# Layer with SSD scan, windowed attention and product-key expert feed-forward

A Trainium2 kernel in raw Bass, and a series of changes to it. Each change is traced through the code, then its result is given.

The kernel runs one layer over 512 tokens in four chunks of 128: input projections, an SSD scan, windowed attention, an output projection, and a feed-forward that picks 16 experts for each of 8 heads per chunk. PE does the projections, transposes and most of the expert sums in eight PSUM banks, DVE the reductions, top-k searches and dot products, ACT the table functions and copies, and Pool some elementwise steps, the gate diagonals and the indirect gathers. SBUF is reused by hand: expert rows land in eleven buffers of `rows` laid over regions that earlier phases used. Every hand-over between engines is a counted semaphore, so a buffer or bank changes owner only where a `wait_ge` covers its last access. The last 29 heads run in a loop in which PE also spreads the norm weights and transposes the next chunk between groups of experts.

## The inputs

The reference program's inputs, by name, type and shape:

~~~text
x: float32 [1, 512, 1024]
norm_mix: float32 [1, 1024]
w_in: float32 [1, 1024, 2312]
conv_w: float32 [1, 4, 1024]
conv_b: float32 [1, 1024]
dt_bias: float32 [1, 8]
a_log: float32 [1, 8]
d_skip: float32 [1, 8]
ssd_norm_w: float32 [1, 512]
attn_sinks: float32 [1, 8]
w_out: float32 [1, 1024, 1024]
rel_bias: float32 [32, 8]
norm_ffn: float32 [1, 1024]
w_query: float32 [1, 1024, 2048]
sub_keys1: float32 [1, 128, 128]
sub_keys2: float32 [1, 128, 128]
expert_down: float32 [1, 16384, 1024]
expert_up: float32 [1, 16384, 1024]
norm_final: float32 [1024]
~~~

## The kernel

This version passes the check below. Parts that the changes do not touch are left out, as marked.

~~~python
import itertools
import math
from contextlib import ExitStack
import numpy as np
import concourse.bass as bass
from concourse import mybir
ALU = mybir.AluOpType
ACT = mybir.ActivationFunctionType
AX = mybir.AxisListType
F32 = mybir.dt.float32
I32 = mybir.dt.int32
U32 = mybir.dt.uint32
P = 128
D = 1024
KT = D // P
SEQ = 512
NT = SEQ // P
HEADS, KV_HEADS, HD = 8, 2, 64
WINDOW = 128
N_BUCKETS, MAX_DISTANCE = 32, 128
SH, SP, SN, SG = 8, 64, 128, 2
SR = SH // SG
CONV = 4
XBC = SH * SP + 2 * SG * SN
NXB = XBC // P
PH, NK, TOPK = 8, 128, 16
SLOTS = PH * TOPK
NS = 4 * SLOTS
NQ = 4 * PH
EPS = 1e-6
NEG = -1e30
LOWEST = -3.0e38
LW = 3 * P
RING = 5
VW = P + SH
S_VD = NXB
S_K = NXB + 1
S_Q = NXB + 2
STEPS = NXB + 6
NBLK = NXB + 9
HEAD_ORDER = (0, 1, 4, 5, 2, 3, 6, 7)
RING_E = 10
WIDER = 60
OUT_HEADS = 3
SHARE = 4
def steps_through(n):
    return n + 1 if n < NXB else n + 2
def ring_slot(n):
    return n % RING if n <= NXB + 4 else (3, 0, 1, 2)[n - NXB - 5]
LAST_IN_RING = [max((i for i in range(n) if ring_slot(i) == ring_slot(n)), default=None) for n in range(NBLK)]
LOADS_IN_RING = [1 + sum(ring_slot(i) == ring_slot(n) for i in range(n)) for n in range(NBLK)]
def by_dve(s):
    return s < OUT_HEADS * TOPK and s % SHARE == SHARE - 1
DVE_DONE = list(itertools.accumulate(int(by_dve(s)) for s in range(NS)))
PE_DONE = [s + 1 - DVE_DONE[s] for s in range(NS)]
ROW_OF = [s % RING_E if s < WIDER else (s - WIDER - 1) % (RING_E + 1) for s in range(NS)]
LAST_USER = [max((u for u in range(s - RING_E - 1, s) if u >= 0 and ROW_OF[u] == ROW_OF[s]), default=None) for s in range(NS)]
TIMES_USED = [sum(ROW_OF[u] == ROW_OF[s] for u in range(s + 1)) for s in range(NS)]
GROUPS = []
# ... lines 60 to 62 left out
N_BEFORE = {s0: i for i, (s0, _) in enumerate(itertools.chain(*GROUPS))}
GROUP_OF = [i for i, (_, _n) in enumerate(itertools.chain(*GROUPS)) for _ in range(_n)]
def layer(nc, x, x_t, w_in_blocks, w_vd, norm_mix, conv_w, conv_b, dt_bias, a_log, d_skip, ssd_norm_w, sinks, w_out,
          rel_bias, bucket_line, norm_ffn, w_query, keys1_t, keys2_t, experts_du, norm_cols, out):
    line_dram = nc.dram_tensor("line_scratch", (P, HEADS * LW), F32, kind="Internal").ap()
    with ExitStack() as ctx:
        def sb(name, shape, dt=F32):
            return ctx.enter_context(nc.sbuf_tensor(name, shape, dt))
        SEMS = {}
        def sem(name):
            if name not in SEMS:
                SEMS[name] = ctx.enter_context(nc.semaphore(name))
            return SEMS[name]
# ... lines 76 to 79 left out
        def slot(i, n=1, of=arena):
            return of[:, i * D:(i + n) * D]
        xnT = slot(0, 4).rearrange("p (t k c) -> p t k c", t=NT, k=KT)
        ring = slot(4, RING).rearrange("p (s k c) -> p s k c", s=RING, k=KT)
        PAD = CONV - 1
# ... lines 85 to 101 left out
        prob = slot(2, 2, arena2).rearrange("p (h k) -> p h k", h=HEADS)
        probT = slot(2, 2, arena2).rearrange("p (b c) -> p b c", b=4)
        early = slot(2, 1, arena2)
        cw = early[:, 64:96].rearrange("p (w j) -> p w j", w=CONV)
        cb = early[:, 96:104]
        line = arena2[0:HEADS, 3 * D:3 * D + LW]
        buckets = arena[0:N_BUCKETS + 1, 18 * D:18 * D + LW]
        r_diag = slot(4, 1, arena2)[:, 0:SEQ].rearrange("p (t c) -> p t c", t=NT)
        r_all = slot(4, 1, arena2)[:, SEQ:2 * SEQ]
        w_home = {q: slot(i, 2, of) for q, i, of in
                  ((0, 0, wide), (1, 2, wide), (2, 0, arena), (3, 2, arena), (5, 6, wide), (6, 8, wide), (7, 10, wide))}
        w_head = [home.rearrange("p (j k c) -> p k j c", k=KT, j=2) for home in w_home.values()]
        w_head.insert(4, slot(14, 4).rearrange("p (b k c) -> p k b c", b=NT, k=KT)[:, :, 0::3, :])
        wo = slot(4, 8, wide).rearrange("p (k c) -> p k c", k=KT)
        yb = slot(12, 2, wide).rearrange("p (c d) -> p c d", c=NT)
        rows = [slot(14, 2, wide), slot(4, 2), slot(6, 2), slot(9, 2), slot(12, 2, wide), slot(0, 2, arena2),
                slot(2, 2, arena2), slot(20, 2), slot(22, 2), slot(11, 2), slot(15, 2)]
        xn2 = [slot(13), slot(5, 1, wide)]
        xn2T = slot(18).rearrange("p (k t) -> p k t", k=KT)
        diag_early = xconv[:, 3]
        diag_late = slot(19).rearrange("p (s c) -> p s c", s=8)
        early_w = slot(14, 1, wide)
        w_late = slot(4, 1, wide)
        w_late_k = w_late.rearrange("p (k c) -> p k c", k=KT)
        def diag(s):
            return (diag_early if s < TOPK else diag_late)[:, s % 8, :]
        one = slot(8)
        sums = one[:, 0:256]
        pval = one[:, 256:288].rearrange("p (s k) -> p s k", s=2)
        pidx = one[:, 288:320].bitcast(U32).rearrange("p (s k) -> p s k", s=2)
        pidf = one[:, 320:352].rearrange("p (s k) -> p s k", s=2)
        tval = one[:, 352:368]
# ... lines 134 to 164 left out
        ps = [ctx.enter_context(nc.psum_tensor(f"ps{i}", [P, 512], F32)) for i in range(8)]
        B_XS, B_BC, B_SEG, B_OFF, B_ACUM, B_ATT, B_SUM = 2, 3, (4, 5), 4, 5, (6, 7), 6
        MIX_BANKS = [(0, 1), (3, 3), (3, 3), (3, 3)]
        XT_BANKS = [(1, 1), (0, 2), (0, 2), (0, 2)]
# ... lines 169 to 180 left out
        acum_neg = sm[:, 0:4, :].rearrange("p i c -> p (i c)")
        def late_weight(q):
            t, r = divmod(q, PH)
            return (2 * t + (r == 6)) if t + 1 < NT and r in (3, 6) else None
# ... lines 185 to 195 left out
        LOADS = {}
        @block.sync
        def _(sp):
# ... lines 199 to 216 left out
            for n in range(2, NBLK):
# ... lines 218 to 231 left out
                if n == 7:
                    sp.wait_ge(sem("line_done"), 1)
                    spread = bass.AP(line_dram.tensor, 0, [[LW, HEADS], [HEADS * LW, P], [1, LW]])
                    sp.dma_start(spread, line.unsqueeze(1).to_broadcast([HEADS, P, LW])).then_inc(sem("line_out"), 16)
                if n == 11:
                    sp.wait_ge(sem("line_out"), 16)
                    skew = bass.AP(line_dram.tensor, P - 1, [[HEADS * LW - 1, P], [LW, HEADS], [1, 2 * P]])
                    sp.dma_start(bias, skew).then_inc(sem("bias_in"), 16)
                    sp.dma_start(wo, w_out.rearrange("(k p) c -> p k c", p=P)).then_inc(sem("wo_in"), 16)
                if n == 12:
                    sp.dma_start(early_w, norm_ffn.to_broadcast([P, D])).then_inc(sem("early_w_in"), 16)
                if n == 14:
                    for q in range(2):
                        sp.dma_start(w_home[q], w_query[q]
                                     ).then_inc(sem(f"wq_in{q}"), 16)
            sp.wait_ge(sem("z_ps"), NT)
            for q in (2, 3):
                sp.dma_start(w_home[q], w_query[q]).then_inc(sem(f"wq_in{q}"), 16)
            sp.wait_ge(sem("wo_half"), 4)
            sp.wait_ge(sem("row_free"), PE_DONE[TOPK - 1])
            for j in range(2):
                sp.dma_start(slot(14 + 3 * j), w_query[4][:, j * D:(j + 1) * D]
                             ).then_inc(sem("wq_in4"), 16)
            sp.wait_ge(sem("wo_half"), 2 * NT)
            for q in range(5, PH):
                sp.dma_start(w_home[q], w_query[q]
                             ).then_inc(sem(f"wq_in{q}"), 16)
            for t in range(NT):
                for b in range(2):
                    sp.wait_ge(sem("final_ready"), 2 * t + b + 1)
                    half = slice(512 * b, 512 * b + 512)
                    sp.dma_start(out[0, t * P:(t + 1) * P, half], xn2[t % 2][:, half]).then_inc(sem(f"stored{t}"), 16)
            for t in range(NT):
                sp.wait_ge(sem(f"stored{t}"), 32)
        @block.gpsimd
        def _(gp):
# ... lines 268 to 286 left out
                gp.wait_ge(sem("state_ready"), c)
                link(gp, g.tensor_tensor(heads(state[:]), heads(state[:]), per_head(dec[:, 2, c * SH:(c + 1) * SH]), ALU.mult),
                     "state_dec", n)
            def add_off(c):
                gp.wait_ge(sem("off_read"), c)
                link(gp, g.tensor_tensor(yb[:, c, :], yb[:, c, :], y2, ALU.add), "y_off", n)
            def gate(c):
                gp.wait_ge(sem("diag_read"), c + 1)
                gp.wait_ge(sem("z_taken"), c + 1)
                link(gp, g.tensor_tensor(yb[:, c, :], yb[:, c, :], zs[c], ALU.mult), "gated", n)
            def gather(s):
                q, i = divmod(s, TOPK)
                b = ROW_OF[s]
                if i == 0:
                    gp.wait_ge(sem("routed"), q + 1)
                if s in (1, 2):
                    gp.wait_ge(sem("z_ps"), NT)
                elif s == 3:
                    gp.wait_ge(sem("y_ps"), NT)
                    gp.wait_ge(sem("off_read"), NT - 1)
                elif s == 4:
                    gp.wait_ge(sem("mixS_ready"), NT)
                elif s == 5:
                    gp.wait_ge(sem("score_sb"), 4 * NT)
                elif s == 6:
                    gp.wait_ge(sem("pv_ps"), NT)
                elif s == 7:
                    gp.wait_ge(sem("score_ps"), 2 * NT)
                elif s == 8:
                    gp.wait_ge(sem("pv_ps"), NT)
                elif s == 9:
                    gp.wait_ge(sem("mixS_ps"), NT)
                    gp.wait_ge(sem("mixA_ps"), NT)
                user = LAST_USER[s]
                if s == WIDER:
                    gp.wait_ge(sem("wo_half"), 2 * NT)
                elif user is not None:
                    if by_dve(user):
                        gp.wait_ge(sem("row_added"), DVE_DONE[user])
                    else:
                        gp.wait_ge(sem("row_free"), PE_DONE[user])
                gp.indirect_dma_start(rows[b], None, experts_du, bass.IndirectOffsetOnAxis(
                    ap=idx[:, (q // PH) % 2, q % PH * TOPK + i:q % PH * TOPK + i + 1], axis=0)
                    ).then_inc(sem(f"row{b}"), 16)
            def gate_diagonal(s):
                q, i = divmod(s, TOPK)
                if i == 0:
                    gp.wait_ge(sem("gates_ready"), q - OUT_HEADS + 1)
                gp.wait_ge(sem("row_free"), PE_DONE[s - 8])
                g.tensor_scalar(diag(s), ident[:], eg[:, q % 2, i:i + 1], None, ALU.mult
# ... lines 337 to 350 left out
            add_off(3)
            gather(3)
            gate(3)
            gather(7)
            gather(1)
            gather(5)
            gather(4)
            gather(8)
            gather(6)
            gather(10)
            gather(9)
            gather(11)
            gather(12)
            gather(13)
            gather(14)
            gather(16)
            gather(15)
            gather(17)
            gather(18)
            gather(19)
            for s in range(20, NS):
                gather(s)
                if s - 2 >= OUT_HEADS * TOPK:
                    gate_diagonal(s - 2)
            gate_diagonal(NS - 2)
            gate_diagonal(NS - 1)
        @block.scalar
        def _(act):
            n = {}
            def copy(o, i, name, func=ACT.Copy, **kw):
                link(act, nc.scalar.activation(o, i, func, **kw), name, n)
            for t in range(NT):
# ... lines 383 to 414 left out
            def gates_z(t):
                act.wait_ge(sem("z_ps"), t + 1)
                act.wait_ge(sem("rz_ready"), 1)
                copy(zs[t], ps[z_bank(t)][:], "z_tanh", ACT.Tanh, scale=rz[:, 0, t:t + 1])
            def ssd_start(c):
                act.wait_ge(sem("nat_ps"), c + 1)
                if c:
                    act.wait_ge(sem("xdt"), c)
                    act.wait_ge(sem("y_skip"), c)
                    act.wait_ge(sem("state_ps"), c)
                    if c > 1:
                        act.wait_ge(sem("y_off"), c - 1)
                copy(xs, ps[B_XS][:], "nat_sb")
                if c == NT - 1:
                    return
                act.wait_ge(sem("cb_ready"), c + 1)
                copy(bnat, ps[B_BC][:, 0:256], "nat_sb")
            def ssd_decay(c):
                for g in range(SG):
                    act.wait_ge(sem("seg_sb"), SG * c + g + 1)
                    for r in range(SR):
                        hh = c * SH + SR * g + r
                        one_head = decay[:, g, r * P:(r + 1) * P]
                        nc.scalar.activation(one_head, one_head, ACT.Exp, bias=acum_neg[:, hh:hh + 1]
                                             ).then_inc(sem("seg_exp"), 1)
            def softmax(c, part):
                if part == 0:
                    act.wait_ge(sem("neg_max"), c + 1)
# ... lines 443 to 455 left out
            def squared_y(c):
                act.wait_ge(sem("gated"), c + 1)
                if c:
                    act.wait_ge(sem("mixS_ps"), c)
                copy(mix_s, yb[:, c, :], "sq_y", ACT.Square, accum_out=sm[:, 5, 0:1])
            def mixed(c, part):
                act.wait_ge(sem(("mixA_ps", "mixS_ps")[part]), c + 1)
                copy(mixT[c][:, 4 * part:4 * part + 4, :], ps[MIX_BANKS[c][part]][:].rearrange("p (k t) -> p k t", k=4),
                     "mixT_sb")
            def squared_half(b):
                act.wait_ge(sem("h_mixed"), b + 1)
                copy(one[:, 512 * b:512 * b + 512], h[:, 0, 512 * b:512 * b + 512], "sq_h", ACT.Square,
                     accum_out=ss[:, 4 * b:4 * b + 1] if b else ss[:, 0:1])
            def squared(t):
                if t == 1:
                    act.wait_ge(sem("wo_half"), 2 * NT)
                else:
                    act.wait_ge(sem(f"stored{t - 2}"), 32)
                act.wait_ge(sem("h_mixed"), 2 * t + 2)
                copy(xn2[t % 2], h[:, t, :], "sq_h", ACT.Square, accum_out=ss[:, 4 + t:5 + t])
            def transposed(t, b):
# ... lines 477 to 490 left out
            def group(s0, n_slots):
                part = slice(s0 % 16, s0 % 16 + n_slots)
                act.wait_ge(sem("dots"), s0 + n_slots)
                nc.scalar.activation(gel[:, part], pre[:, part], ACT.Gelu).then_inc(sem("gelu"), 1)
                act.wait_ge(sem("act_ready"), N_BEFORE[s0] + 1)
# ... lines 496 to 522 left out
            def late_group(s0, n_slots):
                part = slice(s0 % 16, s0 % 16 + n_slots)
                act.wait_ge(sem("dots"), s0 + n_slots)
                nc.scalar.activation(gel[:, part], pre[:, part], ACT.Gelu).then_inc(sem("gelu"), 1)
                act.wait_ge(sem("gelu"), N_BEFORE[s0] + 1)
                for s in range(s0, s0 + n_slots):
                    act.wait_ge(sem("gate_diag"), s - OUT_HEADS * TOPK + 1)
                    nc.scalar.activation(diag(s), diag(s), ACT.Copy, scale=gel[:, s % 16:s % 16 + 1]
                                         ).then_inc(sem("diag"), 1)
# ... lines 532 to 534 left out
                act.wait_ge(sem("acc_half"), t + 1)
                copy(xn2[t % 2][:, 0:512], acc(t, 0)[:], "fin_sq", ACT.Square, accum_out=ss[:, 12:13])
                act.wait_ge(sem("row_free"), PE_DONE[SLOTS * (t + 1) - 1])
                copy(xn2[t % 2][:, 512:], acc(t, 1)[:], "fin_sq", ACT.Square, accum_out=ss[:, 13:14])
                if t == NT - 1:
                    act.wait_ge(sem("mean_sq"), 1)
                    nc.scalar.activation(ss[:, 14:15], ss[:, 14:15], ACT.Sqrt, scale=1.0 / D).then_inc(sem("fin_root"), 1)
            dt_exps()
            values()
            decay_exps()
            ssd_start(0)
            ssd_decay(0)
            ssd_decay(1)
            ssd_start(1)
            softmax(0, 0)
            gates_z(0)
            softmax(0, 1)
            turned(0, 0)
            turned(0, 1)
            squared_y(0)
            turned(0, 2)
            turned(0, 3)
            mixed(0, 1)
            mixed(0, 0)
            ssd_start(2)
            squared_half(0)
            softmax(1, 0)
            ssd_decay(2)
            turned(1, 0)
            gates_z(1)
            softmax(1, 1)
            squared_half(1)
# ... lines 567 to 650 left out
        def _(dve):
# ... lines 652 to 703 left out
            def time_steps():
# ... lines 705 to 720 left out
                TERMS = 9
# ... lines 722 to 750 left out
            def ssd_segments(c):
                for g in range(SG):
                    dve.wait_ge(sem("seg_ps"), SG * c + g + 1)
                    by_head = dec[:, 0, c * SH + SR * g:c * SH + SR * (g + 1)].unsqueeze(2).to_broadcast([P, SR, P])
                    v.tensor_tensor(decay[:, g].rearrange("p (r l) -> p r l", r=SR),
                                    ps[B_SEG[g]][:].rearrange("p (r l) -> p r l", r=SR), by_head, ALU.min
                                    ).then_inc(sem("seg_sb"), 1)
# ... lines 758 to 763 left out
            def ssd_state(c):
                if c:
                    dve.wait_ge(sem("off_ps"), c)
                    dve.wait_ge(sem("y_skip"), c + 1)
                    go(v.tensor_tensor(heads(y2), heads(ps[B_OFF][:]), per_head(dec[:, 1, c * SH:(c + 1) * SH]), ALU.mult), "off_read")
                    if c == NT - 1:
                        return
                    dve.wait_ge(sem("state_ps"), c + 1)
                    dve.wait_ge(sem("state_dec"), c)
                    go(v.tensor_tensor(state[:], state[:], ps[B_BC][:], ALU.add), "state_ready")
                else:
                    dve.wait_ge(sem("state_ps"), 1)
                    go(v.tensor_copy(state[:], ps[B_BC][:]), "state_ready")
            def ssd_diagonal(c):
                dve.wait_ge(sem("y_ps"), c + 1)
                dve.wait_ge(sem("y_skip"), c + 1)
                if c:
                    dve.wait_ge(sem("y_off"), c)
                go(v.tensor_tensor(yb[:, c, :], yb[:, c, :], ps[B_XS][:], ALU.add), "diag_read")
# ... lines 783 to 807 left out
            def attended(c):
                dve.wait_ge(sem("prob_exp"), 9 * c + 9)
                go(v.tensor_tensor(sm[:, 11, :], sm[:, 8, :], sm[:, 9, :], ALU.add))
                go(v.reciprocal(sm[:, 11, :], sm[:, 11, :]))
                dve.wait_ge(sem("pv_ps"), c + 1)
                if c:
                    dve.wait_ge(sem("mixA_ps"), c)
                go(v.tensor_tensor(heads(mix_a), heads(ps[B_SUM][:]), per_head(sm[:, 11, :]), ALU.mult), "mixA_ready")
            def add_projection(c, b):
                dve.wait_ge(sem("wo_half"), 2 * c + b + 1)
                half = slice(512 * b, 512 * b + 512)
                go(v.tensor_tensor(h[:, c, half], h[:, c, half], ps[out_bank(c, b)][:], ALU.add), "h_mixed")
# ... lines 820 to 834 left out
            def half_wait(s_):
                dve.wait_ge(sem(f"half{s_}"), n[f"half{s_}"])
            def search_halves(q):
                dve.wait_ge(sem("s_sb"), q + 1)
                sc = [score[:, q % 3, s_, :] for s_ in range(2)]
                for s_ in range(2):
                    half_step(s_, v.max(pval[:, s_, 0:8], sc[s_]))
                for s_ in range(2):
                    half_wait(s_)
                    half_step(s_, v.max_index(pidx[:, s_, 0:8], pval[:, s_, 0:8], sc[s_]))
                for s_ in range(2):
                    half_wait(s_)
                    half_step(s_, v.match_replace(sc[s_], pval[:, s_, 0:8], sc[s_], LOWEST))
                for s_ in range(2):
                    half_wait(s_)
                    half_step(s_, v.max(pval[:, s_, 8:16], sc[s_]))
                for s_ in range(2):
                    half_wait(s_)
                    half_step(s_, v.max_index(pidx[:, s_, 8:16], pval[:, s_, 8:16], sc[s_]))
                for s_ in range(2):
                    half_wait(s_)
                go(v.tensor_copy(pidf, pidx))
            def search_sums(q):
                go(v.tensor_tensor(sums.rearrange("p (a b) -> p a b", a=TOPK),
                                   pval[:, 0, :].unsqueeze(2).to_broadcast([P, TOPK, TOPK]),
                                   pval[:, 1, :].unsqueeze(1).to_broadcast([P, TOPK, TOPK]), ALU.add))
                go(v.max(tval[:, 0:8], sums))
                go(v.max_index(tpos[:, 0:8], tval[:, 0:8], sums))
                go(v.match_replace(sums, tval[:, 0:8], sums, LOWEST))
                go(v.max(tval[:, 8:16], sums))
                go(v.max_index(tpos[:, 8:16], tval[:, 8:16], sums))
                v.tensor_scalar(tdiff[:, q % 2], tval, tval[:, 0:1], None, ALU.subtract).then_inc(sem("found"), 1)
            def search_indices(q):
                v.tensor_scalar(digit[:, 0, :], tpos, 4, None, ALU.logical_shift_right).then_inc(sem("digit"), 1)
                v.tensor_scalar(digit[:, 1, :], tpos, 15, None, ALU.bitwise_and).then_inc(sem("digit"), 1)
                dve.wait_ge(sem("digit"), 2 * q + 2)
                go(v.tensor_copy(digf, digit))
                go(v.tensor_tensor(hit, digf.unsqueeze(3).to_broadcast([P, 2, TOPK, TOPK]),
                                   iota16.unsqueeze(1).unsqueeze(1).to_broadcast([P, 2, TOPK, TOPK]), ALU.is_equal))
                go(v.tensor_tensor(hit, hit, pidf.unsqueeze(2).to_broadcast([P, 2, TOPK, TOPK]), ALU.mult))
                go(v.tensor_reduce(part, hit, AX.X, ALU.add))
                go(v.scalar_tensor_tensor(idx[:, q // PH % 2, q % PH * TOPK:(q % PH + 1) * TOPK], part[:, 0, :],
                                          float(NK), part[:, 1, :], ALU.mult, ALU.add), "routed")
            def add_row(s):
# ... lines 879 to 882 left out
                v.scalar_tensor_tensor(h[:, t, :], rows[ROW_OF[s]][:, D:2 * D], actv[:, s % 16:s % 16 + 1], h[:, t, :],
                                       ALU.mult, ALU.add).then_inc(sem("row_added"), 1)
            def dots(s0, n_slots):
                for s in range(s0, s0 + n_slots):
                    dve.wait_ge(sem(f"row{ROW_OF[s]}"), 16 * TIMES_USED[s])
                    down = rows[ROW_OF[s]][:, 0:D]
                    v.tensor_tensor_reduce(down, down, xn2[s // SLOTS % 2], 1.0, 0.0, ALU.mult, ALU.add,
                                           pre[:, s % 16:s % 16 + 1]).then_inc(sem("dots"), 1)
                    if s == s0 and s and by_dve(s - 1):
                        add_row(s - 1)
            def gates(s0, n_slots):
                q = s0 // TOPK
                part = slice(s0 % 16, s0 % 16 + n_slots)
                if s0 % TOPK == 0:
                    dve.wait_ge(sem("gate_exp"), q + 1)
                    go(v.reciprocal(gsum[:, q % 2, 1:2], gsum[:, q % 2, 0:1]))
                dve.wait_ge(sem("gelu"), N_BEFORE[s0] + 1)
                v.scalar_tensor_tensor(actv[:, part], gel[:, part], gsum[:, q % 2, 1:2], eg[:, q % 2, part],
                                       ALU.mult, ALU.mult).then_inc(sem("act_ready"), 1)
            def scaled_gates(q):
                dve.wait_ge(sem("gate_exp"), q + 1)
                go(v.reciprocal(gsum[:, q % 2, 1:2], gsum[:, q % 2, 0:1]))
                v.tensor_scalar(eg[:, q % 2], eg[:, q % 2], gsum[:, q % 2, 1:2], None, ALU.mult
                                ).then_inc(sem("gates_ready"), 1)
            def finish(t):
                final = xn2[t % 2]
                if t + 1 < NT:
                    dve.wait_ge(sem("late_w"), 4 * t + 4)
                dve.wait_ge(sem("fin_sq"), 2 * t + 2)
                if t == NT - 1:
# ... lines 913 to 975 left out
            ssd_state(3)
            scores(3, 0)
            ssd_diagonal(3)
            scores(3, 1)
            maxima(3)
            dots(0, 1)
            search_halves(1)
            ssd_norm(3)
            search_sums(1)
            gates(0, 1)
            dots(1, 1)
            attended(3)
            gates(1, 1)
            dots(2, 2)
            gates(2, 2)
            dots(4, 4)
            gates(4, 4)
            search_indices(1)
            dots(8, 4)
            gates(8, 4)
            dots(12, 4)
            search_halves(2)
            gates(12, 4)
            dots(16, 4)
            gates(16, 4)
            dots(20, 4)
            gates(20, 4)
            search_sums(2)
            search_indices(2)
            add_projection(1, 0)
            dots(24, 4)
            gates(24, 4)
            dots(28, 4)
            gates(28, 4)
            add_projection(1, 1)
            search_halves(3)
            add_projection(2, 0)
            dots(32, 4)
            gates(32, 4)
            dots(36, 4)
            search_sums(3)
            gates(36, 4)
            dots(40, 4)
            gates(40, 4)
            search_indices(3)
            scaled_gates(3)
            dots(44, 4)
            search_halves(4)
            gates(44, 4)
            add_projection(2, 1)
            add_projection(3, 0)
            for q in range(OUT_HEADS, NQ):
                t, r = divmod(q, PH)
                for s0, n_slots in GROUPS[q]:
                    dots(s0, n_slots)
                    done = s0 + n_slots - q * TOPK
                    if q == OUT_HEADS and done == 4:
                        add_projection(NT - 1, 1)
                    if done == 4 and q + 1 < NQ:
                        search_sums(q + 1)
                    if done == 8 and q + 1 < NQ:
                        search_indices(q + 1)
                        scaled_gates(q + 1)
                    if done == 12 and r == 0 and t:
                        finish(t - 1)
                    if done == 16 and q + 2 < NQ:
                        search_halves(q + 2)
                    if done == 12:
                        if r == 4 and t + 1 < NT:
                            dve.wait_ge(sem("late_w"), 4 * t + 2)
                            norm_ffn_tile(t + 1, w_late)
            finish(NT - 1)
        @block.tensor
        def _(pe):
# ... lines 1050 to 1071 left out
            def project_z(t):
                if t == 0:
                    for i in range(4):
                        pe.wait_ge(sem(f"ring{ring_slot(NXB + 5 + i)}"), 16 * LOADS_IN_RING[NXB + 5 + i])
                    pe.wait_ge(sem("proj_out"), NXB + 4)
                elif t == 1:
                    pe.wait_ge(sem("h_mixed"), 1)
                else:
                    pe.wait_ge(sem("z_taken"), t)
                for i in range(4):
                    for k in range(KT):
                        last = mm(ps[z_bank(t)][:, i * P:(i + 1) * P], xnT[:, t, k, :],
                                  ring[:, ring_slot(NXB + 5 + i), k, :], start=(k == 0), stop=(k == KT - 1))
                last.then_inc(sem("z_ps"), 1)
            def project_values():
                pe.wait_ge(sem("wvd_in"), 16)
# ... lines 1088 to 1093 left out
            def ssd_start(c):
                tc = slice(c * P, (c + 1) * P)
                if c == 0:
                    pe.wait_ge(sem("conv_act"), NXB)
                else:
                    pe.wait_ge(sem("diag_read"), c)
                    pe.wait_ge(sem("state_ready"), c)
                for j in range(4):
                    nc.tensor.transpose(ps[B_XS][:, j * P:(j + 1) * P], xconv[:, c, j, :], ident[:])
                for g in range(SG if c < NT - 1 else 0):
                    nc.tensor.transpose(ps[B_BC][:, g * P:(g + 1) * P], xconv[:, c, 4 + g, :], ident[:])
                for g in range(SG):
                    last = mm(ps[B_BC][:, (2 + g) * P:(3 + g) * P], xconv[:, c, 4 + g, :], xconv[:, c, 6 + g, :],
                              start=True, stop=True)
                last.then_inc(sem("nat_ps"), 1)
            def ssd_segments(c):
                if c == 0:
                    pe.wait_ge(sem("decays"), 3)
                    pe.wait_ge(sem("acum_rows"), 1)
                else:
                    pe.wait_ge(sem("seg_sb"), SG * c)
                    if c > 1:
                        pe.wait_ge(sem("off_read"), c - 1)
                for r in range(SR):
                    for g in range(SG):
                        rows_g = slice(64 * g, 64 * g + 32)
                        pick = 64 * g + c * SR + r
                        ins = mm(ps[B_SEG[g]][:, r * P:(r + 1) * P], ident[rows_g, pick:pick + 1].to_broadcast([32, P]),
                                 acum_rows[rows_g, :], start=True, stop=True)
                        if r == SR - 1:
                            ins.then_inc(sem("seg_ps"), 1)
            def decay_sums():
                pe.wait_ge(sem("a_ready"), 1)
                mm(ps[B_ACUM][:, 0:32], tri[:], a, start=True, stop=True)
                mm(ps[B_ACUM][:, 32:64], ones[:], a, start=True, stop=True).then_inc(sem("acum_ps"), 1)
                pe.wait_ge(sem("a_padded"), SG)
                mm(ps[4][:, 0:P], a_pad, tri[:], start=True, stop=True).then_inc(sem("acum_rows_ps"), 1)
            def ssd_off(c):
                tc = slice(c * P, (c + 1) * P)
                pe.wait_ge(sem("seg_sb"), SG * c + 1)
                pe.wait_ge(sem("state_ready"), c)
                for g in range(SG):
                    last = mm(ps[B_OFF][:, g * 256:(g + 1) * 256], xconv[:, c, 6 + g, :], state[:, g * 256:(g + 1) * 256],
                              start=True, stop=True)
                last.then_inc(sem("off_ps"), 1)
            def ssd_state(c):
                pe.wait_ge(sem("nat_sb"), 2 * c + 2)
                pe.wait_ge(sem("xend"), c + 1)
                for g in range(SG):
                    last = mm(ps[B_BC][:, g * 256:(g + 1) * 256], bnat[:, g * P:(g + 1) * P],
                              xend[:, g * 256:(g + 1) * 256], start=True, stop=True)
                last.then_inc(sem("state_ps"), 1)
            def ssd_diagonal(c):
                pe.wait_ge(sem("lm_ready"), SG * (c + 1))
                for hh in range(SH):
                    last = mm(ps[B_XS][:, hh * SP:(hh + 1) * SP], decay[:, hh // SR, (hh % SR) * P:(hh % SR + 1) * P],
                              xdt[:, hh * SP:(hh + 1) * SP], start=True, stop=True)
                last.then_inc(sem("y_ps"), 1)
            def scores(c, part):
# ... lines 1153 to 1162 left out
                for j in range(2):
                    for kv in range(KV_HEADS):
                        half = slice(HD * kv, HD * kv + HD)
                        last = mm(ps[B_ATT[kv]][:, j * 256 + k0:j * 256 + 256], qkT[half, 1 + 2 * part + j, tc],
                                  qkT[half, 0, c * P - P + k0:(c + 1) * P], start=True, stop=True)
                last.then_inc(sem("score_ps"), 1)
            def turn_probs(c, b):
                pe.wait_ge(sem("prob_exp"), 9 * c + 2 * b + 2)
                if b >= 2:
                    pe.wait_ge(sem("pt_sb"), 4 * c + b - 1)
                for hh in (2 * b, 2 * b + 1):
                    for kb in range(0 if c else 1, 2):
                        i = (hh % 2) * 2 + kb
                        last = nc.tensor.transpose(ps[B_ATT[b % 2]][:, i * P:(i + 1) * P],
                                                   prob[:, hh, kb * P:(kb + 1) * P], ident[:])
                last.then_inc(sem("pt_ps"), 1)
            def attend(c):
                pe.wait_ge(sem("pt_sb"), 4 * c + 3)
                for hh in range(HEADS):
                    kv = hh // 2 % 2
                    if hh == 6:
                        pe.wait_ge(sem("pt_sb"), 4 * c + 4)
                    for kb in range(0 if c else 1, 2):
                        i = (hh % 2) * 2 + kb
                        last = mm(ps[B_SUM][:, hh * HD:(hh + 1) * HD], probT[:, hh // 2, i * P:(i + 1) * P],
                                  v_sb[:, c - 1 + kb, kv * HD:(kv + 1) * HD], start=(kb == 0 or c == 0),
                                  stop=(kb == 1))
                last.then_inc(sem("pv_ps"), 1)
            def turn_mix(c, part):
                pe.wait_ge(sem(("mixA_ready", "mixS_ready")[part]), c + 1)
                if c == 0 and part == 0:
                    pe.wait_ge(sem("proj_out"), NXB + 5)
                elif c == 0:
                    pe.wait_ge(sem("z_taken"), 1)
                elif c == 1 and part:
                    pe.wait_ge(sem("cb_ready"), NT)
                else:
                    pe.wait_ge(sem("mixT_sb"), 2 * c + 1 - part)
                for k in range(4):
                    last = nc.tensor.transpose(ps[MIX_BANKS[c][part]][:, k * P:(k + 1) * P],
                                               (mix_a, mix_s)[part][:, k * P:(k + 1) * P], ident[:])
                last.then_inc(sem(("mixA_ps", "mixS_ps")[part]), 1)
            def out_piece(c, b, k):
                if k == 0:
# ... lines 1207 to 1213 left out
                    else:
                        pe.wait_ge(sem("h_mixed"), 2 * c + b - 1)
                ins = mm(ps[out_bank(c, b)][:], mixT[c][:, k, :], wo[:, k, b * 512:(b + 1) * 512], start=(k == 0),
                         stop=(k == KT - 1), skip_group_check=True)
# ... lines 1218 to 1222 left out
            def transpose_normed(t, part):
                if part == 0:
                    pe.wait_ge(sem("xn2_ready"), t + 1)
                    if t == 1:
                        pe.wait_ge(sem("h_mixed"), 2 * NT)
                elif t == 0:
                    pe.wait_ge(sem("xn2T_sb"), 1)
                for k in range(4 * part, 4 * part + 4):
                    last = nc.tensor.transpose(ps[XT_BANKS[t][part]][:, k % 4 * P:(k % 4 + 1) * P],
                                               xn2[t % 2][:, k * P:(k + 1) * P], ident[:])
                last.then_inc(sem("xn2T_ps"), 1)
            def query(q):
                if q < PH:
                    pe.wait_ge(sem(f"wq_in{q}"), 32 if q == 4 else 16)
                if q % PH == 0:
                    pe.wait_ge(sem("xn2T_sb"), 2 * (q // PH) + 2)
                if q in (1, 2):
                    pe.wait_ge(sem("s_sb"), q)
# ... lines 1241 to 1276 left out
            def experts(s0, n_slots):
                for s in range(s0, s0 + n_slots):
                    if not by_dve(s):
                        expert(s)
            def pieces(first, end):
                for i in range(first, end):
                    out_piece(1 + i // TOPK, i % TOPK // KT, i % KT)
            def late_weights(i):
                pe.wait_ge(sem("late_diag"), KT * (i + 1))
                if i == 0:
                    pe.wait_ge(sem("h_mixed"), 2 * NT)
                elif i % 2:
                    pe.wait_ge(sem("xn2T_sb"), 2 * (i // 2 + 2))
                else:
                    pe.wait_ge(sem("late_w"), 2 * i)
                for half in range(2):
                    mm(ps[2 * half][:].rearrange("p (k c) -> p k c", k=4), ones[:], w_late_k[:, 4 * half:4 * half + 4, :],
                       start=True, stop=True).then_inc(sem("late_ps"), 1)
            def add_residual(t):
                pe.wait_ge(sem("h_mixed"), 2 * t + 2)
                if t == 0:
                    pe.wait_ge(sem("row_added"), DVE_DONE[-1])
                for b in range(2):
                    mm(acc(t, b)[:], ident[:], h[:, t, b * 512:(b + 1) * 512], start=False, stop=False,
                       skip_group_check=True)
            pe.wait_ge(sem("first_in"), 16)
            project_tile(0)
            project_tile(1)
            project_tile(2)
            project_tile(3).then_inc(sem("step_ps"), 1)
            project(1)
            project(2)
            pe.wait_ge(sem("r_diag"), NT)
            mm(ps[5][:], ones[:], r_diag.rearrange("p t c -> p (t c)"), start=True, stop=True).then_inc(sem("r_ps"), 1)
            pe.wait_ge(sem("line_in"), 32)
            pe.wait_ge(sem("rb_ones"), 1)
            mm(ps[4][0:HEADS, 0:LW], rb[:], buckets, start=True, stop=True).then_inc(sem("line_ps"), 1)
            for n_step in range(3, NXB):
                project(n_step)
# ... lines 1316 to 1318 left out
            project(S_Q + 1)
            decay_sums()
            ssd_start(0)
            project(S_Q + 2)
            ssd_state(0)
            ssd_segments(0)
            project(S_Q + 3)
            ssd_diagonal(0)
            scores(0, 0)
            ssd_segments(1)
            ssd_start(1)
            scores(0, 1)
            ssd_off(1)
            project_z(0)
            ssd_state(1)
            turn_probs(0, 0)
            turn_probs(0, 1)
            ssd_diagonal(1)
            ssd_segments(2)
            turn_probs(0, 2)
            ssd_start(2)
            turn_probs(0, 3)
            attend(0)
            turn_mix(0, 1)
            turn_mix(0, 0)
            scores(1, 0)
            out_half(0, 0)
            scores(1, 1)
            ssd_off(2)
            out_half(0, 1)
            ssd_state(2)
            turn_probs(1, 0)
            project_z(1)
            ssd_diagonal(2)
            project_z(2)
            turn_probs(1, 1)
            turn_probs(1, 2)
# ... lines 1356 to 1412 left out
            keyed(4)
            pieces(24, 28)
            pieces(28, 32)
            experts(36, 4)
            pieces(32, 36)
            experts(40, 4)
            pieces(36, 40)
            experts(44, 4)
            pieces(40, 44)
            pieces(44, 48)
            for q in range(OUT_HEADS, NQ):
                t, r = divmod(q, PH)
                for s0, n_slots in GROUPS[q]:
                    experts(s0, n_slots)
                    done = s0 + n_slots - q * TOPK
                    if done == 12 and late_weight(q) is not None:
                        late_weights(late_weight(q))
                    if done == 8 and r == PH - 1 - t // (NT - 1):
                        add_residual(t)
                    if done == 8 and q + 2 < NQ:
                        query(q + 2)
                    if done == 12 and q + 2 < NQ:
                        keyed(q + 2)
                    if done == 12 and r == 5 and t + 1 < NT:
                        transpose_normed(t + 1, 0)
                        transpose_normed(t + 1, 1)
def bucket_lines():
    dist = P + P - 1 - np.arange(LW)
    n = np.maximum(dist, 0)
    exact = N_BUCKETS // 2
    nf = np.maximum(n, 1).astype(np.float32)
# ... lines 1444 to 1452 left out
def kernel(**inputs):
# ... lines 1454 to 1469 left out
    def by_rows(m):
        return _np.ascontiguousarray(m.reshape(KT, P, m.shape[1]).transpose(1, 0, 2).reshape(P, -1))
# ... lines 1472 to 1485 left out
    for name, a in host.items():
        a = _np.ascontiguousarray(a)
        arrays[f"in_{name}_dram"] = a
        args.append(nc.dram_tensor(f"in_{name}_dram", a.shape, _mybir.dt.from_np(a.dtype), kind="ExternalInput").ap())
    out = nc.dram_tensor("out_0_dram", (1, SEQ, D), F32, kind="ExternalOutput").ap()
# ... lines 1491 to 1494 left out
~~~

## The check

Each version is built for the chip and then run in the instruction-level simulator with its race detector on. The run must end, and the outputs must be finite and agree with the reference within bounds. A version can fail by a data race (a PSUM bank conflict among them), a semaphore race, a deadlock, NaN or inf, wrong values, a read of memory that it has not written, or a refusal by the build. The simulator fills memory that was never written with NaN and refuses most reads of bytes that still belong to an earlier tile.

## Change 1, to the kernel above

This one passes the check and is taken as given; some later changes start from it.

~~~diff
--- before.py
+++ after.py
@@ -1292,6 +1292,15 @@
                 for half in range(2):
                     mm(ps[2 * half][:].rearrange("p (k c) -> p k c", k=4), ones[:], w_late_k[:, 4 * half:4 * half + 4, :],
                        start=True, stop=True).then_inc(sem("late_ps"), 1)
+            def filler(q, done):
+                pe.wait_ge(sem("h_mixed"), 2 * NT)
+                past = q + 1 if done == TOPK else q
+                n_late = sum(late_weight(i) is not None for i in range(past))
+                if n_late:
+                    pe.wait_ge(sem("late_w"), 2 * n_late)
+                pe.wait_ge(sem("xn2T_sb"), 2 + 2 * sum(i % PH == 5 and i // PH + 1 < NT for i in range(past)))
+                for i in range(8):
+                    mm(ps[2][:, 0:P], ident[:], ident[:], start=True, stop=True)
             def add_residual(t):
                 pe.wait_ge(sem("h_mixed"), 2 * t + 2)
                 if t == 0:
@@ -1425,6 +1434,8 @@
                 for s0, n_slots in GROUPS[q]:
                     experts(s0, n_slots)
                     done = s0 + n_slots - q * TOPK
+                    if done in (4, TOPK) and OUT_HEADS < q < NQ - 2:
+                        filler(q, done)
                     if done == 12 and late_weight(q) is not None:
                         late_weights(late_weight(q))
                     if done == 8 and r == PH - 1 - t // (NT - 1):
~~~

## Change 2, to the kernel above

~~~diff
--- before.py
+++ after.py
@@ -114,8 +114,9 @@
         w_head.insert(4, slot(14, 4).rearrange("p (b k c) -> p k b c", b=NT, k=KT)[:, :, 0::3, :])
         wo = slot(4, 8, wide).rearrange("p (k c) -> p k c", k=KT)
         yb = slot(12, 2, wide).rearrange("p (c d) -> p c d", c=NT)
-        rows = [slot(14, 2, wide), slot(4, 2), slot(6, 2), slot(9, 2), slot(12, 2, wide), slot(0, 2, arena2),
-                slot(2, 2, arena2), slot(20, 2), slot(22, 2), slot(11, 2), slot(15, 2)]
+        rows = [slot(14, 2, wide), slot(4, 2), slot(6, 2), slot(20, 2),
+                slot(9, 2), slot(0, 2, arena2), slot(12, 2, wide), slot(2, 2, arena2),
+                slot(22, 2), slot(11, 2), slot(15, 2)]
         xn2 = [slot(13), slot(5, 1, wide)]
         xn2T = slot(18).rearrange("p (k t) -> p k t", k=KT)
         diag_early = xconv[:, 3]
@@ -302,10 +303,10 @@
                 if s in (1, 2):
                     gp.wait_ge(sem("z_ps"), NT)
                 elif s == 3:
+                    gp.wait_ge(sem("score_ps"), 2 * NT)
+                elif s == 4:
                     gp.wait_ge(sem("y_ps"), NT)
                     gp.wait_ge(sem("off_read"), NT - 1)
-                elif s == 4:
-                    gp.wait_ge(sem("mixS_ready"), NT)
                 elif s == 5:
                     gp.wait_ge(sem("score_sb"), 4 * NT)
                 elif s == 6:
~~~

The change reorders the buffers in `rows` and moves some of the waits in `gather` to other values of `s`. Two things are to be checked: whether the waits ahead of `gather(6)` cover the last access to `yb` in `slot(12, 2, wide)`, and whether the waits ahead of `gather(7)` cover the last reads of `prob` and `probT` in `slot(2, 2, arena2)`.

`rows[6]` is now `slot(12, 2, wide)`, where `yb` lies. Ahead of `gather(6)` Pool has run `add_off(3)`, `gate(3)` and the gathers 3, 7, 1, 5, 4 and 8, and its own wait is `pv_ps` at 4, a count of `attend`. The wait on `mixS_ready`, which the kernel above sets before the one early gather into this slot, now precedes no gather. The row is reached five gathers after `gather(7)`.

`rows[7]` is now `slot(2, 2, arena2)`, the bytes of `prob` and `probT`. The branch for `s == 7` is untouched and waits for `score_ps` at 8, which PE raises when the last scores are in PSUM. Pool calls `gather(7)` right after `gate(3)`, whose `diag_read` at 4 comes from DVE's `ssd_diagonal(3)`. DVE runs `scores(3, 1)` and `maxima(3)` after that, and PE's `turn_probs(3, b)` and `attend(3)` follow.

The waits on `score_sb` at 16 and `pv_ps` at 4 stand at gathers 5, 8 and 6, behind `gather(7)`. The DMA can overwrite `prob` while `maxima(3)` still reads it, which is a data race.

Verdict: it fails with a data race.

Result: the version failed with a data race.

~~~text
RaceCondition: Single-core race (core 0)
WRITE(arena2) without proper synchronization with prior op READ(arena2) which is DVE instruction #260, but this WRITE is only synchronized with DVE instructions through #257. The current op is SDMA packets on SWDGE queue 0 (qPoolDynamic) engines 0,1,2,3,4,5,6,7,8,9,10,11,12,13,14,15 (#3 on engine 0).
Prior Instruction I-6403 : DVE TensorReduce wait:S[score_sb]>=16 out=[dt.float32@sm_set+80:[[96, 128], [1, 8]]] in=[dt.float32@arena2_set+2048:[[6144, 128], [256, 8], [1, 256]]] op=AluOpType.max axis=AxisListType.X  update:S[dve_step]++1
[cut]
~~~

## Change 3, on top of change 1

~~~diff
--- before.py
+++ after.py
@@ -1293,7 +1293,6 @@
                     mm(ps[2 * half][:].rearrange("p (k c) -> p k c", k=4), ones[:], w_late_k[:, 4 * half:4 * half + 4, :],
                        start=True, stop=True).then_inc(sem("late_ps"), 1)
             def filler(q, done):
-                pe.wait_ge(sem("h_mixed"), 2 * NT)
                 past = q + 1 if done == TOPK else q
                 n_late = sum(late_weight(i) is not None for i in range(past))
                 if n_late:
@@ -1434,7 +1433,7 @@
                 for s0, n_slots in GROUPS[q]:
                     experts(s0, n_slots)
                     done = s0 + n_slots - q * TOPK
-                    if done in (4, TOPK) and OUT_HEADS < q < NQ - 2:
+                    if done in (4, TOPK) and q + 2 < NQ:
                         filler(q, done)
                     if done == 12 and late_weight(q) is not None:
                         late_weights(late_weight(q))
~~~

The change removes the `h_mixed` wait from `filler` and extends its calls to the head `q == OUT_HEADS`. Two things are to be checked: whether the `late_w` wait at the end of that head can be met before PE goes on to later experts, and whether the last `add_projection` reads of `ps[2]` are ordered before the first `filler` writes that bank.

`late_weight(3)` is 0, so PE issues `late_weights(0)` at `done == 12` of head 3. The call at `done == TOPK` has `past` 4 and `n_late` 1 and waits for `late_w` at 2. Both matmuls that raise `late_ps` precede that wait, so it asks for no later matmul; `late_weights(0)` has also waited for `h_mixed` at 8 by then.

At `done == 4` of head 3, `past` is 3. `late_weight` is None for heads 0 to 2, so no `late_w` wait is made, and `xn2T_sb` at 2 is what `query(0)` already waited for. `filler` thus writes `ps[2]` straight after the experts of slots 48 to 51.

On DVE the dots of those slots come before `add_projection(NT - 1, 1)`, so work that follows from them says nothing about its read of `ps[2]`. That read waits only for `wo_half` at 8, whose pieces end with `pieces(44, 48)`. PE's write and DVE's read of one bank are unordered, which the Trainium skill's page "PSUM — Partial Sum Buffer" describes as an unarbitrated collision that corrupts data.

Verdict: it fails with a data race.

Result: the version failed with a data race.

~~~text
PsumBankConflict: PSUM bank conflict (core 0): DVE READ(ps2) and the earlier PE WRITE(ps2) both use PSUM bank 2, partitions 0-31, and nothing orders them: the earlier instruction is PE instruction #819 and engine DVE is only synchronized with PE instructions through #809. Two engines may not access one 2048-byte PSUM bank within the same 32-partition quadrant at the same time, reads included and whether or not their bytes overlap (here partitions 0-127 on PE and 0-127 on DVE): the bank is one single-ported RAM per partition and the hardware does not arbitrate. On trn2 the NEFF runs to completion and NRT reports TRAINIUM_NC_ERROR_TYPE_PSUM_COLLISION (NRT_EXEC_COMPLETED_WITH_ERR, code 1004), a colliding read can return corrupted data and a colliding Activation or DVE write is mostly dropped; measured for every pairing of a PE write, an Activation read or write and a DVE read or write in one block, clean across quadrants and across banks. Order the two with a semaphore wait, or put them on different banks. (neuron-cc's scheduler fences such pairs, in a pass concourse does not run; Tile serializes the accesses to each PSUM bank.)
[cut]
~~~

## Change 4, on top of change 1

~~~diff
--- before.py
+++ after.py
@@ -1293,7 +1293,6 @@
                     mm(ps[2 * half][:].rearrange("p (k c) -> p k c", k=4), ones[:], w_late_k[:, 4 * half:4 * half + 4, :],
                        start=True, stop=True).then_inc(sem("late_ps"), 1)
             def filler(q, done):
-                pe.wait_ge(sem("h_mixed"), 2 * NT)
                 past = q + 1 if done == TOPK else q
                 n_late = sum(late_weight(i) is not None for i in range(past))
                 if n_late:
~~~

The change removes the wait on `h_mixed` from `filler` and leaves its calls and its other two waits in place. Two things are to be checked: whether the waits in `experts` before the first `filler` already order it after the last `add_projection` read of `ps[2]`, and whether the `late_w` and `xn2T_sb` counts cover every later reader of that bank.

The first call of `filler` is at `q == 4`, `done == 4`. One head earlier, at `done == 12`, `late_weight(3)` is 0, so PE runs `late_weights(0)`, which waits for `h_mixed` at `2 * NT`. `h_mixed` rises once per `add_projection`, eight calls in all, and DVE's last is `add_projection(NT - 1, 1)`. The matmuls of `late_weights(0)` therefore start after every such read of `ps[2]`. By the Trainium skill's page "PSUM — Partial Sum Buffer", matmuls start and complete in program order, so `filler` is ordered too, whatever `experts` waits for.

After that `ps[2]` is written by `late_weights` and by part 1 of `transpose_normed`, both at `done == 12`. At `done == 4`, `past` is `q`; at `TOPK` it is `q + 1`, so it takes in this head's write. Each `late_weights` call counts two in `late_w`: head 4 waits for 2, the end of head 6 for 4. Each transposed tile counts two in `xn2T_sb`: the end of head 5 waits for 4.

Those two waits are unchanged from the version it starts from, and dropping a wait adds no condition that could block PE.

Verdict: it passes the check.

Result: the version passed the check.
